# A change to a kernel

A Trainium2 kernel in Tile. Each change is traced through the code before it is run; then its result is given, and at the end why.

## The inputs

From the reference program:

~~~python
D_MODEL = 1024
BATCH = 1
SEQ = 1024
DEPTH = 2
CTX_LEN = 256
GRID_W = 64
EPS = 1e-6
N_MOD = 6
HEAD_DIM = 64
ATTN_WIDTH = D_MODEL // 2
N_HEADS = ATTN_WIDTH // HEAD_DIM
N_KV_HEADS = 2
Q_PER_KV = N_HEADS // N_KV_HEADS
ROPE_THETA = 10000.0
ATTN_BLOCK = 128
SSD_WIDTH = D_MODEL - ATTN_WIDTH
SSD_HEAD_DIM = 64
SSD_HEADS = SSD_WIDTH // SSD_HEAD_DIM
SSD_GROUPS = 2
HEADS_PER_GROUP = SSD_HEADS // SSD_GROUPS
D_STATE = 128
CONV_WIDTH = 5
SSD_CHUNK = 128
D_FF = -(-8 * D_MODEL // (3 * 256)) * 256
Q_DIM = N_HEADS * HEAD_DIM
KV_DIM = N_KV_HEADS * HEAD_DIM
BC_DIM = SSD_GROUPS * D_STATE
XBC_DIM = SSD_WIDTH + 2 * BC_DIM
IN_DIM = Q_DIM + 2 * KV_DIM + SSD_WIDTH + XBC_DIM + SSD_HEADS
IN_SPLITS = (Q_DIM, Q_DIM + KV_DIM, Q_DIM + 2 * KV_DIM, Q_DIM + 2 * KV_DIM + SSD_WIDTH,
             Q_DIM + 2 * KV_DIM + SSD_WIDTH + XBC_DIM)
kernel_name = 'hybrid_attn_ssd_dit_trunk'
_drawn_inputs = setup_inputs
def setup_inputs(seed: int = 0) -> dict:
    key = jax.random.key(seed)
    ks = jax.random.split(key, 24)
    f32 = jnp.float32
    L = DEPTH
    def nrm(k, shape, scale):
        return jax.random.normal(k, shape, f32) * scale
    def gain(k, shape):
        return 1.0 + 0.05 * jax.random.normal(k, shape, f32)
    dt0 = jnp.exp(jax.random.uniform(ks[14], (L, 2, SSD_HEADS), f32, math.log(1e-3), math.log(1e-1)))
    dt_bias = dt0 + jnp.log(-jnp.expm1(-dt0))
    a_log = jnp.log(jax.random.uniform(ks[15], (L, 2, SSD_HEADS), f32, 1.0, 16.0))
    nk = jax.random.split(ks[6], 4)
    return {
        'x': nrm(ks[0], (BATCH, SEQ, D_MODEL), 1.0),
        'c': nrm(ks[1], (BATCH, D_MODEL), 1.0),
        'ctx': nrm(ks[2], (BATCH, CTX_LEN, D_MODEL), 1.0),
        'c_ctx': nrm(ks[3], (D_MODEL,), 1.0),
        'w_mod': nrm(ks[4], (L, D_MODEL, N_MOD * D_MODEL), 0.5 * D_MODEL ** -0.5),
        'b_mod': nrm(ks[5], (L, N_MOD * D_MODEL), 0.02),
        'norm_mix_pre': gain(nk[0], (L, D_MODEL)),
        'norm_mix_post': gain(nk[1], (L, D_MODEL)),
        'norm_ffn_pre': gain(nk[2], (L, D_MODEL)),
        'norm_ffn_post': gain(nk[3], (L, D_MODEL)),
        'w_in': nrm(ks[10], (L, D_MODEL, IN_DIM), D_MODEL ** -0.5),
        'q_norm': gain(ks[11], (L, HEAD_DIM)),
        'k_norm': gain(ks[12], (L, HEAD_DIM)),
        'conv_w': nrm(ks[13], (L, CONV_WIDTH, XBC_DIM), CONV_WIDTH ** -0.5),
        'conv_b': nrm(ks[16], (L, XBC_DIM), 0.02),
        'dt_bias_fwd': dt_bias[:, 0],
        'dt_bias_bwd': dt_bias[:, 1],
        'a_log_fwd': a_log[:, 0],
        'a_log_bwd': a_log[:, 1],
        'd_skip': 1.0 + 0.1 * jax.random.normal(ks[17], (L, SSD_HEADS), f32),
        'ssd_norm': gain(ks[18], (L, SSD_WIDTH)),
        'w_out': nrm(ks[19], (L, D_MODEL, D_MODEL), D_MODEL ** -0.5),
        'w_gate': nrm(ks[20], (L, D_MODEL, D_FF), D_MODEL ** -0.5),
        'w_up': nrm(ks[21], (L, D_MODEL, D_FF), D_MODEL ** -0.5),
        'w_down': nrm(ks[22], (L, D_FF, D_MODEL), D_FF ** -0.5),
    }
def setup_inputs(seed=0):
    import zlib
    import numpy as np
    out = dict(_drawn_inputs(seed))
    spreads = {}
    factors = {'ctx': 5.034,
     'norm_ffn_post': 2.768,
     'q_norm': 8.0,
     'k_norm': 8.0,
     'conv_b': 5.386,
     'd_skip': 3.893,
     'ssd_norm': 2.801}
    for name, (base, spread) in spreads.items():
        noise = np.random.default_rng([zlib.crc32(name.encode()), seed]).standard_normal(out[name].shape)
        drawn = base * np.exp(spread * noise) if base else spread * noise
        out[name] = jnp.asarray(drawn.astype(out[name].dtype))
    for name, factor in factors.items():
        out[name] = (out[name] * factor).astype(out[name].dtype)
    return out
~~~

## The kernel

This version passes the check below. Parts that the changes do not touch are left out, as marked.

~~~python
# ... lines 1 to 3 stand in the diff
import concourse.bacc as bacc
import concourse.tile as tile
from concourse import mybir
F32 = mybir.dt.float32
F32R = mybir.dt.float32r
AF = mybir.ActivationFunctionType
ALU = mybir.AluOpType
AX = mybir.AxisListType
PSUM = bass.MemoryType.PSUM
DRAM = bass.MemoryType.DRAM
P = 128
D = 1024
KT = D // P
CTX = 256
LAT = 1024
TOK = CTX + LAT
NT = TOK // P
NCT = CTX // P
DEPTH = 2
NH = 8
HD = 64
DFF = 2816
NFF = DFF // P
EPS = 1e-6
ROWW = CTX + LAT + 6
XW = ROWW
# ... lines 30 to 39 stand in the diff
    tok = np.arange(LAT)
    row = (tok // 64).astype(np.float32)
    col = (tok % 64).astype(np.float32)
    ang = np.concatenate([row[:, None] * freqs, col[:, None] * freqs], axis=1).astype(np.float64)
    c, s = np.cos(ang).astype(np.float32), np.sin(ang).astype(np.float32)
    rope = np.concatenate([c, c, -s, s], axis=1)
    return np.ascontiguousarray(cst), np.ascontiguousarray(rope)
class Trunk:
    def __init__(self, nc, tc, es, I, out):
        self.nc, self.tc, self.es, self.I, self.out = nc, tc, es, I, out
        pool = lambda name, **kw: es.enter_context(tc.tile_pool(name=name, reuse_waits="tile", **kw))
        self.cst = pool("cst", bufs=1)
        self.raw = pool("raw", bufs=2)
        self.wr = pool("wr", bufs=5)
        self.big = pool("big", bufs=1)
        self.xp = pool("xp", bufs=5)
        self.s2p = pool("s2", bufs=7)
        self.sm = pool("sm", bufs=8)
# ... lines 58 to 68 stand in the diff
        self.junk = self.cst.tile([P, 512], F32, name="junk")
        self.mhalf = self.cst.tile([P, 16], F32, name="mhalf")
        nc.gpsimd.memset(self.mhalf, -0.5)
        d = lambda name, shape: self.dr.tile(shape, F32, name=name)
        self.mod_d = [d(f"mod{l}", [2, 6 * D]) for l in range(DEPTH)]
        self.x_d = [d(f"xs{i}", [TOK, D]) for i in range(2 * DEPTH)]
# ... lines 75 to 81 stand in the diff
        self.cols = {}
    def psw(self):
        return self.psm.tile([P, 512], F32, tag="w", bufs=5, name="ps_w")
    def pss(self):
        return self.psm.tile([P, 512], F32, tag="s", bufs=3, name="ps_s")
    def x(self, dt=F32, n=D):
        t = self.xp.tile([P, XW], F32, tag="x", name="xt")
        return t[:, :n] if dt is F32 else t[:, :n].bitcast(dt)
    def s2(self, dt=F32, n=512):
        t = self.s2p.tile([P, 512], F32, tag="s2", name="s2t")
        return t[:, :n] if dt is F32 else t[:, :n].bitcast(dt)
    def split(self, hi, lo, src, eng=None):
        self.nc.scalar.copy(hi, src)
        (eng or self.nc.vector).tensor_tensor(lo, src, hi.bitcast(F32), op=ALU.subtract)
    RING = 5
    def unit(self, parts, shape, dst=None):
        nc = self.nc
        n = int(np.prod(shape))
        r = self.raw.tile([P, 1024], F32, tag="raw", name="raw_t")
        rv = r[:, :n].rearrange("p (a b) -> p a b", a=shape[0])
        for sl, ap in parts:
            nc.sync.dma_start(rv[:, :, sl], ap)
        w = dst if dst is not None else self.wr.tile([P, 2, 1024], F32R, tag="w", name="w_t")
        self.split(w[:, 0, :n], w[:, 1, :n], r[:, :n], nc.gpsimd)
        return w[:, :, :n].rearrange("p s (a b) -> p s a b", a=shape[0])
    def plan(self):
        I = self.I
        seq = []
        kp = lambda w, a, b: w[:, a:b].rearrange("(k p) n -> p k n", p=P)
        def chunk(l, name, c0, n, extra=None):
            w = I["w_in"][l]
            for i in range(KT // 2):
                rows = w[i * 2 * P:(i + 1) * 2 * P]
                parts = [(slice(0, n), kp(rows, c0, c0 + n))]
                m = n
                if extra:
                    parts.append((slice(n, n + extra[1]), kp(rows, extra[0], extra[0] + extra[1])))
                    m = n + extra[1]
                seq.append(((l, name, i), parts, (2, m)))
        for l in range(DEPTH):
            for ct in range(8):
                c0 = 1280 + ct * P
# ... lines 124 to 140 left out
    def pump(self):
        while self.nemit < len(self.seq):
# ... lines 143 to 145 left out
            key, parts, shape = self.seq[i]
# ... lines 147 to 152 left out
    def mm3(self, out, st, mv, first, last):
        mm = self.nc.tensor.matmul
        mm(out, st[0], mv[0], start=first, stop=False)
        mm(out, st[0], mv[1], start=False, stop=False)
        mm(out, st[1], mv[0], start=False, stop=last)
    def rstd(self, ss, n, w=1):
        nc = self.nc
        r = self.sm.tile([P, 16], F32, tag="rstd", name="rstd_t")[:, :w]
        nc.gpsimd.tensor_scalar(r, ss, 1.0 / n, EPS, op0=ALU.mult, op1=ALU.add)
        nc.gpsimd.tensor_tensor(r, r, self.mhalf[:, :w], op=ALU.pow)
        return r
    def row_rstd(self, parts, n):
        nc = self.nc
        ss = self.sm.tile([P, 4], F32, tag="ss", name="ss_t")
        for i, a in enumerate(parts):
            nc.scalar.activation(self.junk[:, :a.shape[-1]], a, AF.Square, accum_out=ss[:, i:i + 1])
        if len(parts) == 2:
            nc.gpsimd.tensor_tensor(ss[:, 2:3], ss[:, 0:1], ss[:, 1:2], op=ALU.add)
            return self.rstd(ss[:, 2:3], n)
        return self.rstd(ss[:, 0:1], n)
    def silu_c(self):
        nc = self.nc
        ps = self.psw
        c16 = self.cst.tile([16, P], F32, name="c16")
        nc.sync.dma_start(c16[0:8], self.I["c"].rearrange("o (k p) -> (o k) p", p=P))
        nc.sync.dma_start(c16[8:16], self.I["c_ctx"].rearrange("(k p) -> k p", p=P))
        nc.scalar.activation(c16, c16, AF.Silu)
        t = ps()
        nc.tensor.transpose(t[:, 0:16], c16, self.ident[:16, :16])
# ... lines 182 to 233 stand in the diff
        s0 = 3 * which
        rows = self.s2(n=P)
        for i in range(2):
            for v in range(2):
                src = self.mod_d[l][v, (s0 + i) * D:(s0 + i + 1) * D].rearrange("(k p) -> k p", p=P)
                nc.sync.dma_start(rows[16 * i + 8 * v:16 * i + 8 * v + 8], src)
        w = self.I["norm_ffn_pre" if which else "norm_mix_pre"]
        nc.sync.dma_start(rows[32:40], w[l].rearrange("(k p) -> k p", p=P))
        t = ps()
        nc.tensor.transpose(t[:, 0:40], rows[0:40], self.ident[:40, :40])
        cc = self.cst.tile([P, 40], F32, name=f"cols{l}{which}")
        nc.vector.tensor_copy(cc, t[:, 0:40])
        for v in range(2):
            s = cc[:, 16 + 8 * v:24 + 8 * v]
            nc.vector.scalar_tensor_tensor(s, s, 1.0, cc[:, 32:40], op0=ALU.add, op1=ALU.mult)
        self.cols[l, which] = cc
    def prenorm(self, xs, dst, col0, l, which, v):
        nc = self.nc
        ps = self.psw
        cc = self.cols[l, which]
        n = len(xs) * P
        for a in xs:
            r = self.row_rstd([a[:, 0:512], a[:, 512:1024]], D)
            nc.gpsimd.tensor_scalar(a, a, r, 1.0, op0=ALU.mult, op1=ALU.mult)
        for k2 in range(0, KT, 2):
            t = ps()
            h = self.s2()
            for k in range(2):
                kt = k2 + k
                for j, a in enumerate(xs):
                    nc.tensor.transpose(t[:, k * n + j * P:k * n + (j + 1) * P], a[:, kt * P:(kt + 1) * P], self.ident)
            for k in range(2):
                kt = k2 + k
# ... lines 267 to 276 left out
    def hT_alloc(self, which):
        n = CTX if which == "hc" else 512
        return self.big.tile([P, KT, 2, n], F32R, tag=which, name=which)
# ... lines 280 to 286 left out
    def w_tok(self, l, name, m, tiles, proc, filler=None):
        for t in tiles:
            h, o = self.hslice(t)
            p = self.pss()
            for kt in range(KT):
                u = self.U[l, name, kt // 2]
                self.mm3(p[:, :m], (h[:, kt, 0, o:o + P], h[:, kt, 1, o:o + P]), (u[:, 0, kt % 2], u[:, 1, kt % 2]),
                         kt == 0, kt == KT - 1)
                if t == tiles[-1] and kt % 2:
                    self.free(l, name, kt // 2)
            proc(t, p)
            if filler:
                filler()
    def xbc(self, l, filler=None):
        nc, tc = self.nc, self.tc
        ps = self.psw
# ... lines 303 to 324 left out
        def conv(ct, row, ctx):
            o0 = 0 if ctx else 258
            n = ROWW - 4 - o0
            acc = self.x(n=n)
# ... lines 329 to 349 left out
        with tc.tile_pool(name=f"conv{l}", bufs=4, reuse_waits="tile") as self.convp:
# ... lines 351 to 367 left out
    def qk(self, l, t, p, nh, wname):
        nc = self.nc
        n = nh * HD
        pv = p.rearrange("p (h d) -> p h d", d=HD)
        sq = self.junk[:, :n]
        nc.scalar.activation(sq, p, AF.Square)
        ss = self.sm.tile([P, 8], F32, tag="ss8", name="ss8")[:, :nh]
        nc.vector.tensor_reduce(ss, sq.rearrange("p (h d) -> p h d", d=HD), axis=AX.X, op=ALU.add)
        r = self.rstd(ss, HD, nh)
        qn = self.s2(n=n)
        qv = qn.rearrange("p (h d) -> p h d", d=HD)
        nc.vector.tensor_tensor(qv, pv, r.unsqueeze(2).broadcast_to([P, nh, HD]), op=ALU.mult)
        w = self.qkw[l, wname]
        a = self.s2(n=n)
        av = a.rearrange("p (h d) -> p h d", d=HD)
        if t < NCT:
            nc.vector.tensor_tensor(av, qv, w[:, 0:HD].unsqueeze(1).broadcast_to([P, nh, HD]), op=ALU.mult)
            return av
        rt = self.sm.tile([P, 2 * HD], F32, tag="rope", bufs=2, name="rope_t")
        nc.sync.dma_start(rt, self.I["rope"][(t - NCT) * P:(t - NCT + 1) * P, :])
        nc.gpsimd.tensor_tensor(rt, rt, w, op=ALU.mult)
        nc.vector.tensor_tensor(av, qv, rt[:, 0:HD].unsqueeze(1).broadcast_to([P, nh, HD]), op=ALU.mult)
        b = self.s2(n=n)
        bv = b.rearrange("p (h s d) -> p h s d", s=2, d=32)
        sw = qn.rearrange("p (h s d) -> p h s d", s=2, d=32)
        tb = rt[:, HD:].rearrange("p (s d) -> p s d", d=32)
        for s in range(2):
            nc.vector.tensor_tensor(bv[:, :, s], sw[:, :, 1 - s], tb[:, s].unsqueeze(1).broadcast_to([P, nh, 32]), op=ALU.mult)
        nc.vector.tensor_tensor(a, a, b, op=ALU.add)
        return av
    def kv_proc(self, l, t, p):
# ... lines 399 to 413 stand in the diff
        st = self.x(F32R).rearrange("p (h c d) -> p h c d", c=2, d=HD)
        self.split(st[:, :, 0], st[:, :, 1], q)
        o = self.x(F32R)
        for g in range(2):
            pt = self.psw()
            for h in range(4):
# ... lines 420 to 429 stand in the diff
        for nm in ("q_norm", "k_norm"):
            w = self.cst.tile([P, 2 * HD], F32, tag=nm, name=f"{nm}{l}")
            a = self.I[nm][l:l + 1, :]
            nc.sync.dma_start(w[:, 0:64], a.broadcast_to([P, 64]))
            nc.sync.dma_start(w[:, 64:96], a[:, 32:64].broadcast_to([P, 32]))
            nc.sync.dma_start(w[:, 96:128], a[:, 0:32].broadcast_to([P, 32]))
            self.qkw[l, nm] = w
    def ssd_prep(self, l, kv):
        nc = self.nc
        ps = self.psw
        n = NT * 8
        bias = self.sm.tile([P, 16], F32, tag="dtb", bufs=2, name="dtbias")
        A = self.sm.tile([P, 16], F32, tag="dtA", bufs=2, name="dtA")
        self.dsk = kv.tile([P, 8], F32, name="dsk")
        nc.sync.dma_start(self.dsk, self.I["d_skip"][l:l + 1, :].broadcast_to([P, 8]))
        for d, nm in enumerate(("fwd", "bwd")):
            nc.sync.dma_start(bias[:, 8 * d:8 * d + 8], self.I["dt_bias_" + nm][l:l + 1, :].broadcast_to([P, 8]))
            nc.sync.dma_start(A[:, 8 * d:8 * d + 8], self.I["a_log_" + nm][l:l + 1, :].broadcast_to([P, 8]))
        nc.scalar.activation(A, A, AF.Exp)
        u, v, w = self.s2(n=2 * n), self.s2(n=2 * n), self.s2(n=2 * n)
        dt = self.dt = kv.tile([P, 2, NT, 8], F32, name="dt")
        dtf = dt[:].rearrange("p d t h -> p (d t h)")
        bb = lambda a, d: a[:, 8 * d:8 * d + 8].unsqueeze(1).broadcast_to([P, NT, 8])
        v4 = lambda a: a.rearrange("p (d t h) -> p d t h", d=2, h=8)
        for d in range(2):
            nc.vector.tensor_tensor(dt[:, d], self.dt_raw[:], bb(bias, d), op=ALU.add)
        nc.vector.scalar_tensor_tensor(u, dtf, -1.0, dtf, op0=ALU.mult, op1=ALU.max)
        nc.scalar.activation(u, u, AF.Exp, scale=-1.0)
        nc.vector.tensor_scalar(v, u, 2.0, None, op0=ALU.add)
        nc.vector.reciprocal(v, v)
        nc.vector.tensor_tensor(u, u, v, op=ALU.mult)
        nc.vector.tensor_tensor(v, u, u, op=ALU.mult)
        nc.vector.tensor_scalar(w, v, 1.0 / 17.0, 1.0 / 15.0, op0=ALU.mult, op1=ALU.add)
        for m in (13.0, 11.0, 9.0, 7.0, 5.0, 3.0, 1.0):
            nc.vector.tensor_tensor(w, w, v, op=ALU.mult)
            nc.vector.tensor_scalar(w, w, 1.0 / m, None, op0=ALU.add)
        nc.vector.scalar_tensor_tensor(w, u, 2.0, w, op0=ALU.mult, op1=ALU.mult)
        nc.vector.scalar_tensor_tensor(dtf, dtf, 0.0, w, op0=ALU.max, op1=ALU.add)
        for d in range(2):
            nc.vector.scalar_tensor_tensor(v4(u)[:, d], dt[:, d], -1.0, bb(A, d), op0=ALU.mult, op1=ALU.mult)
        ex = self.ex = kv.tile([P, 3, 2, NT, 8], F32, name="ex")
        exf = ex[:].rearrange("p a d t h -> p (a d t h)")
        p = ps()
        for i, m in enumerate((self.m_le, self.m_ge, self.m_gt, self.m_lt, self.ones, self.ones)):
            nc.tensor.matmul(p[:, i * n:(i + 1) * n], m, u[:, (i % 2) * n:(i % 2 + 1) * n], start=True, stop=True)
        nc.scalar.activation(exf, p[:, 0:6 * n], AF.Exp)
        nc.vector.tensor_tensor(ex[:, 1], ex[:, 1], dt[:], op=ALU.mult)
        nc.scalar.activation(v, u, AF.Exp)
        p = ps()
        for d in range(2):
            nc.tensor.transpose(p[:n, d * P:(d + 1) * P], v[:, d * n:(d + 1) * n], self.ident)
        e = self.s2(n=2 * P)
        nc.vector.tensor_copy(e[:n], p[:n, 0:2 * P])
        nc.vector.memset(e[:n, 0:1], 0.0)
# ... lines 484 to 489 stand in the diff
        hb8 = lambda a: a.unsqueeze(2).broadcast_to([P, 8, HD])
        v8 = lambda a: a.rearrange("p (h d) -> p h d", d=HD)
        need = lambda c: l == 0 or c >= NCT
        H = [None, None]
        zero = self.s2()
        nc.gpsimd.memset(zero, 0.0)
        for d in range(2):
            c0 = self.ORDER[d][0]
            if need(c0):
                nc.scalar.dma_start(self.h_d[l][c0, :, d], zero)
        for k in range(NT - 1):
            for d in range(2):
# ... lines 502 to 504 left out
                nc.vector.tensor_tensor(v8(xb[:, 0:512]), v8(xb[:, 0:512]), hb8(self.ex[:, 1, d, c]), op=ALU.mult)
                p = self.psw()
# ... lines 507 to 509 left out
                nxt = self.s2()
                if H[d] is None:
                    nc.scalar.copy(nxt, p)
                else:
                    nc.gpsimd.tensor_tensor(v8(nxt), v8(H[d]), hb8(self.ex[:, 2, d, c]), op=ALU.mult)
                    nc.vector.tensor_tensor(nxt, nxt, p, op=ALU.add)
                H[d] = nxt
# ... lines 517 to 554 stand in the diff
            for d in range(2):
                for g in range(2):
                    nc.tensor.matmul(pi[d][:, g * 256:(g + 1) * 256], bc[:, 2 + g], hin[:, d, g * 256:(g + 1) * 256], start=True, stop=True)
# ... lines 558 to 574 stand in the diff
            for k in range(4):
                nc.tensor.transpose(pt[:, k * P:(k + 1) * P], y[:, k * P:(k + 1) * P], self.ident)
            m = self.x(F32R).rearrange("p (k s n) -> p k s n", k=4, s=2)
# ... lines 578 to 588 stand in the diff
        w = self.x()
        nc.sync.dma_start(g, self.mod_d[l][v:v + 1, sec * D:(sec + 1) * D].broadcast_to([P, D]))
        nc.sync.dma_start(w, self.I[wname][l:l + 1, :].broadcast_to([P, D]))
        nc.gpsimd.tensor_tensor(g, g, w, op=ALU.mult)
        return g
    def postnorm(self, halves, acc, t, grow, src, dst, pool_add=False):
        nc = self.nc
        r = self.row_rstd(halves, D)
        xt = self.x()
        nc.sync.dma_start(xt, self.x_src(src, t))
        for i in range(2):
            s = slice(i * 512, (i + 1) * 512)
            nc.vector.scalar_tensor_tensor(acc[:, s], halves[i], r, grow[:, s], op0=ALU.mult, op1=ALU.mult)
# ... lines 602 to 614 stand in the diff
        wo = [self.U[l, "o", kt] for kt in range(self.RING)]
        for kt in range(self.RING, KT):
            i = kt - self.RING
            dst = hb[:, i * 2048:(i + 1) * 2048].rearrange("p (s n) -> p s n", s=2)
            wo.append(self.unit([(slice(0, 1024), w[kt * P:(kt + 1) * P, :].unsqueeze(1))], (1, 1024), dst))
        tiles = list(range(0 if l == 0 else NCT, NT))
        units = [(t, g, hp) for t in tiles for g in range(2) for hp in range(2)]
        qs, prs, lat = {}, {}, {}
        def load_q(t):
            qs[t] = []
            for c in range(2):
# ... lines 626 to 629 left out
                qs[t].append(q)
        def scores(u):
            t, g, hp = u
            nk = (NCT if t < NCT else NT) * P
            if t not in qs:
                load_q(t)
            pr = []
            for h in range(2):
                hd = 4 * g + 2 * hp + h
                pb = pbuf[count["p"] % 6][:, :nk]
                count["p"] += 1
                st = self.sm.tile([P, 8], F32, tag="att", bufs=12, name="att_st")
                n = 0
                for j in range(0, nk, 512):
# ... lines 644 to 650 stand in the diff
                if n > 1:
                    nmx = st[:, 3:4]
                    nc.vector.tensor_reduce(nmx, st[:, 0:n], axis=AX.X, op=ALU.min)
                nc.scalar.activation(pb, pb, AF.Exp, bias=nmx, scale=-1.0, accum_out=st[:, 4:5])
                nc.vector.reciprocal(st[:, 5:6], st[:, 4:5])
                nc.gpsimd.tensor_scalar(pb, pb, st[:, 5:6], 1.0, op0=ALU.mult, op1=ALU.mult)
                pr.append(pb)
            prs[u] = pr
        def values(u):
            t, g, hp = u
            nk = NCT if t < NCT else NT
            pr = prs.pop(u)
            av = self.psw()[:, 0:256]
            for k2 in range(0, nk, 2):
                tp = self.psw()
# ... lines 666 to 678 stand in the diff
            o = self.s2(n=P)
            for r in range(2):
                nc.vector.tensor_tensor(o[64 * r:64 * r + 64], av[0:64, r * P:(r + 1) * P], lo[0:64, r * P:(r + 1) * P], op=ALU.add)
            ma = mxa[t % 2]
            self.split(ma[:, 2 * g + hp, 0], ma[:, 2 * g + hp, 1], o)
        grow = {}
        def oproj(t):
# ... lines 686 to 688 left out
            ms = self.x(F32R).rearrange("p (k s n) -> p k s n", k=4, s=2)
            nc.gpsimd.dma_start(ms, self.mix_d[l][t].rearrange("p (k s n) -> p k s n", k=4, s=2))
            halves = []
            for n in range(2):
                p = self.psw()
                for kt in range(KT):
                    m = mxa[t % 2][:, kt] if kt < 4 else ms[:, kt - 4]
                    u = wo[kt][:, :, 0, n * 512:(n + 1) * 512]
                    self.mm3(p, (m[:, 0], m[:, 1]), (u[:, 0], u[:, 1]), kt == 0, kt == KT - 1)
                halves.append(p)
            self.postnorm(halves, self.x(), t, grow[v], 2 * l - 1, self.x_d[2 * l][t * P:(t + 1) * P, :])
        scores(units[0])
        for i, u in enumerate(units):
# ... lines 702 to 707 stand in the diff
        for kt in range(self.RING):
            self.free(l, "o", kt)
    def pre_pair(self, span, i, src, l, which):
        nm, t0, n = span
        if i == 0:
            self.hT[nm] = self.hT_alloc(nm)
        t = t0 // P + 2 * i
# ... lines 715 to 717 left out
        self.prenorm(xs, self.hT[nm], t * P - t0, l, which, 1 if nm == "hc" else 0)
# ... lines 719 to 721 left out
    def ffn(self, l, grp, spans, acc, filler=None, done=None):
# ... lines 723 to 725 left out
        def gateup(ff):
            ps = {}
            for kind in "gu":
                u = self.U[l, kind, grp, ff]
                for nm, t0, n in spans:
                    h = self.hT[nm]
                    p = self.psw()
                    for kt in range(KT):
                        self.mm3(p[:, :n], (u[:, 0, kt], u[:, 1, kt]), (h[:, kt, 0, :], h[:, kt, 1, :]), kt == 0, kt == KT - 1)
                    ps[kind, nm] = p
                self.free(l, kind, grp, ff)
            for nm, t0, n in spans:
# ... lines 738 to 740 left out
                hd = self.x(F32R, n=2 * n).rearrange("p (s n) -> p s n", s=2)
# ... lines 742 to 765 left out
        for ff in range(1, NFF):
# ... lines 767 to 769 left out
            if filler:
                filler(ff)
        down([LAST, LAST + 1])
    def finish(self, l, t, acc, pool_add=False):
        v = 1 if t < NCT else 0
        if self.fgrow[0] != (l, v):
            self.fgrow = ((l, v), self.gate_row(l, 5, "norm_ffn_post", v))
        a = acc[t]
        dst = self.x_d[1][t * P:(t + 1) * P, :] if l == 0 else self.out[0, (t - NCT) * P:(t - NCT + 1) * P, :]
        return self.postnorm([a[:, 0:512], a[:, 512:1024]], a, t, self.fgrow[1], 2 * l, dst, pool_add)
    def finish_pair(self, span, i, acc):
# ... lines 781 to 784 left out
        xs = [self.finish(0, t + j, acc) for j in range(2)]
        self.prenorm(xs, self.hT[nm], t * P - t0, 1, 0, 1 if nm == "hc" else 0)
def emit(nc, tc, I, out, dump=None):
    with ExitStack() as es:
        k = Trunk(nc, tc, es, I, out)
        k.hT, k.fgrow = {}, (None, None)
        k.plan()
        SC, SA, SB = k.SPANS
        tiles = list(range(NT))
        step = lambda g: lambda *a: next(g, None)
        k.silu_c()
        k.mod_first()
        k.mod_cols(0, 0)
# ... lines 798 to 824 stand in the diff
                A = lambda t, tag, n: accp.tile([P, D], F32, tag=tag, bufs=n, name="ffn_acc")
                if l == 0:
# ... lines 827 to 842 stand in the diff
                            k.finish_pair(span, i, acc)
                        if ff == 0:
                            accb.update({t: A(t, "acc", 6) for t in range(6, 10)})
                    k.ffn(0, 1, (SB,), accb, fill_b)
                    for i in range(2):
                        k.finish_pair(SB, i, accb)
                else:
                    hc = k.big.tile([P, 4096], F32, tag="hc", name="acc_c")
                    acc = {t: hc[:, (t - 2) * D:(t - 1) * D] if t < 6 else A(t, "acc", 4) for t in range(NCT, NT)}
                    k.pre_span(SA, 2, 1, 1)
                    k.pre_span(SB, 2, 1, 1)
                    k.ffn(1, 0, (SA, SB), acc, None, lambda t: k.finish(1, t, acc, t % 2 == 1))
NAMES = ["x", "c", "ctx", "c_ctx", "w_mod", "b_mod", "norm_mix_pre", "norm_mix_post", "norm_ffn_pre", "norm_ffn_post",
         "w_in", "q_norm", "k_norm", "conv_w", "conv_b", "dt_bias_fwd", "dt_bias_bwd", "a_log_fwd", "a_log_bwd", "d_skip",
         "ssd_norm", "w_out", "w_gate", "w_up", "w_down"]
def kernel(**inputs):
    from concourse.bass_utils import run_bass_kernel_spmd
    nc = bacc.Bacc("TRN2", target_bir_lowering=False, num_devices=1)
    cst, rope = consts()
    arrays, I = {}, {}
    for name in NAMES:
        arrays["in_" + name] = np.ascontiguousarray(inputs[name])
    arrays["in_cst"], arrays["in_rope"] = cst, rope
    for name, a in arrays.items():
        I[name[3:]] = nc.dram_tensor(name, a.shape, mybir.dt.from_np(a.dtype), kind="ExternalInput").ap()
    out = nc.dram_tensor("out_x", (1, LAT, D), F32, kind="ExternalOutput").ap()
    with tile.TileContext(nc, schedule_with_timeline_sim=True) as tc:
        emit(nc, tc, I, out)
    r = run_bass_kernel_spmd(nc, [arrays], core_ids=[0])
    return r.results[0]["out_x"]
~~~

## The check

Each version is built for the chip and then run in the instruction-level simulator with its race detector on. The run must end, and the outputs must be finite and agree with the reference within bounds. A version can fail by a data race, a semaphore race, a deadlock, NaN or inf, wrong values, a read of memory that it has not written, or a refusal by the build. The simulator fills memory that was never written with NaN and refuses most reads of bytes that still belong to an earlier tile. Tile gives a tile its slot at its first write; tiles of one tag take their slots in the order in which the code first writes them, while other ready work may be reordered; a deadlock over slots is found when the kernel is built.

## Change 1, to the kernel above

~~~diff
--- before.py
+++ after.py
@@ -1,3 +1,4 @@
+import itertools
 from contextlib import ExitStack
 import numpy as np
 import concourse.bass as bass
@@ -30,10 +31,10 @@
 def consts():
     i = np.arange(P)
     j, k = i[:, None], i[None, :]
-    sel = np.zeros((P, 32), np.float32)
-    for v in range(2):
-        sel[v::32, v] = 1.0
-    parts = [j == k, j <= k, j > k, j >= k, j < k, np.ones((P, P), bool), sel]
+    pick = np.zeros((P, 2 * NT), np.float32)
+    for n in range(2 * NT):
+        pick[n, n] = pick[32 + n, n] = 1.0
+    parts = [j == k, j <= k, j > k, j >= k, j < k, np.ones((P, P), bool), pick]
     cst = np.concatenate([np.asarray(p, np.float32) for p in parts], axis=1)
     n = np.arange(16, dtype=np.float32)
     freqs = (np.float32(10000.0) ** (-n / np.float32(16))).astype(np.float32)
@@ -58,11 +59,12 @@
         self.psm = es.enter_context(tc.tile_pool(name="psm", bufs=1, space=PSUM, reuse_waits="tile"))
         self.grp = pool("grow", bufs=1)
         self.dr = es.enter_context(tc.tile_pool(name="dr", bufs=1, space=DRAM))
-        c = self.cst.tile([P, 6 * P + 32], F32, name="cst_all")
+        c = self.cst.tile([P, 6 * P + 2 * NT], F32, name="cst_all")
         nc.sync.dma_start(c, I["cst"])
         self.ident = c[:, 0:P]
         self.m_le, self.m_gt, self.m_ge, self.m_lt, self.ones = (c[:, k * P:(k + 1) * P] for k in range(1, 6))
-        self.sel = c[:, 6 * P:6 * P + 32]
+        self.pick = self.cst.tile([64, 2 * NT], F32R, name="pick")
+        nc.vector.tensor_copy(self.pick, c[0:64, 6 * P:6 * P + 2 * NT])
         ir = self.cst.tile([P, P], F32R, name="ident_r")
         nc.vector.tensor_copy(ir, self.ident)
         self.ident_r = ir
@@ -75,7 +77,8 @@
         self.xtok_d = [d(f"xtok{l}", [TOK, 768]) for l in range(DEPTH)]
         self.bc_d = [d(f"bc{l}", [4, P, TOK]) for l in range(DEPTH)]
         self.q_d = [d(f"q{l}", [NT, P, 1024]) for l in range(DEPTH)]
-        self.z_d = [d(f"z{l}", [TOK, 512]) for l in range(DEPTH)]
+        self.k_d = [d(f"k{l}", [P, 2, TOK]) for l in range(DEPTH)]
+        self.v_d = [d(f"v{l}", [NT, P, 256]) for l in range(DEPTH)]
         self.ea_d = [d(f"ea{l}", [2, NT, 8, P]) for l in range(DEPTH)]
         self.h_d = [d(f"hs{l}", [NT, P, 2, 512]) for l in range(DEPTH)]
         self.mix_d = [d(f"mix{l}", [NT, P, 1024]) for l in range(DEPTH)]
@@ -182,52 +185,43 @@
         self.cT = self.cst.tile([P, KT, 32], F32, name="cT")
         nc.vector.memset(self.cT, 0.0)
         nc.vector.tensor_copy(self.cT[:, :, 0:2], t[:, 0:16].rearrange("p (v k) -> p k v", v=2))
-    def mod_half(self, l, sec, h, tiles):
-        nc = self.nc
-        c0 = sec * D + h * 512
-        acc = self.psw()
-        for i in range(KT // 2):
-            r = tiles(i)
-            q, kh = i // 2, i % 2
+    def mod_section(self, l, sec, tiles, ps):
+        nc = self.nc
+        acc = ps()
+        for kt in range(KT):
+            r = tiles(kt)
             for j in range(4):
-                nc.tensor.matmul(acc[32 * j:32 * j + 32, q * 256:(q + 1) * 256], self.cT[:, 4 * kh + j, :], r[:, j], start=kh == 0,
-                                 stop=kh == 1, tile_position=(0, 32 * j))
-            if i < KT // 2 - 1:
+                nc.tensor.matmul(acc[32 * j:32 * j + 32, 0:256], self.cT[:, kt, :], r[:, j * 256:(j + 1) * 256], start=kt == 0,
+                                 stop=kt == KT - 1, tile_position=(0, 32 * j))
+            if kt < KT - 1:
                 yield
-        bm = self.s2()
-        nc.vector.memset(bm[0:32], 0.0)
-        nc.sync.dma_start(bm[0:2], self.I["b_mod"][l:l + 1, c0:c0 + 512].broadcast_to([2, 512]))
-        mp = self.s2()
-        nc.scalar.copy(mp, acc)
-        t = self.psw()
-        nc.tensor.matmul(t[0:32], self.sel, mp, start=True, stop=True, tile_position=(0, 0))
-        nc.vector.tensor_tensor(bm[0:32], bm[0:32], t[0:32], op=ALU.add)
-        nc.scalar.dma_start(self.mod_d[l][:, c0:c0 + 512], bm[0:2])
+        bm = self.s2(n=256)
+        nc.gpsimd.memset(bm, 0.0)
+        for j in range(4):
+            c0 = sec * D + j * 256
+            nc.sync.dma_start(bm[32 * j:32 * j + 2], self.I["b_mod"][l:l + 1, c0:c0 + 256].broadcast_to([2, 256]))
+        nc.vector.tensor_tensor(bm, bm, acc[:, 0:256], op=ALU.add)
+        for j in range(4):
+            nc.sync.dma_start(self.mod_d[l][:, sec * D + j * 256:sec * D + (j + 1) * 256], bm[32 * j:32 * j + 2])
         yield
-    def mod_src(self, l, sec, h, i):
-        c0 = sec * D + h * 512 + (i // 2) * 256
-        r0 = (i % 2) * 4 * P
-        return self.I["w_mod"][l, r0:r0 + 4 * P, c0:c0 + 256].rearrange("(k p) n -> p k n", p=P)
-    def mod_stream(self, l, secs):
+    def mod_src(self, l, sec, kt):
+        return self.I["w_mod"][l, kt * P:(kt + 1) * P, sec * D:(sec + 1) * D]
+    def mod_stream(self, l, secs, ps):
         for sec in secs:
-            for h in range(2):
-                def tiles(i):
-                    r = self.raw.tile([P, 1024], F32, tag="raw", name="raw_m")[:].rearrange("p (k n) -> p k n", k=4)
-                    self.nc.sync.dma_start(r, self.mod_src(l, sec, h, i))
-                    return r
-                yield from self.mod_half(l, sec, h, tiles)
+            def tiles(kt):
+                r = self.raw.tile([P, 1024], F32, tag="raw", name="raw_m")
+                self.nc.sync.dma_start(r, self.mod_src(l, sec, kt))
+                return r
+            yield from self.mod_section(l, sec, tiles, ps)
     def mod_first(self):
         st = {}
         for sec, tag in ((0, "hb"), (1, "ha")):
-            st[sec] = self.big.tile([P, 8192], F32, tag=tag, name="mod_st")
-            for h in range(2):
-                for i in range(4):
-                    o = (4 * h + i) * 1024
-                    self.nc.sync.dma_start(st[sec][:, o:o + 1024].rearrange("p (k n) -> p k n", k=4), self.mod_src(0, sec, h, i))
+            st[sec] = self.big.tile([P, KT, 1024], F32, tag=tag, name="mod_st")
+            for kt in range(KT):
+                self.nc.sync.dma_start(st[sec][:, kt], self.mod_src(0, sec, kt))
         for sec in range(2):
-            for h in range(2):
-                for _ in self.mod_half(0, sec, h, lambda i: st[sec][:, (4 * h + i) * 1024:(4 * h + i + 1) * 1024].rearrange("p (k n) -> p k n", k=4)):
-                    pass
+            for _ in self.mod_section(0, sec, lambda kt: st[sec][:, kt], self.psw):
+                pass
     def mod_cols(self, l, which):
         nc = self.nc
         ps = self.psw
@@ -399,15 +393,19 @@
         nc = self.nc
         nc.vector.tensor_copy(self.dt_raw[:, t, :], p[:, 256:264])
         pv = p[:, 128:256].rearrange("p (g d) -> p g d", d=HD)
-        vh = self.vst[:, t, :, 0:HD]
-        self.split(vh, self.vst[:, t, :, HD:], pv)
+        vs = self.s2(F32R, 256)
+        vv = vs.rearrange("p (g c d) -> p g c d", g=2, c=2)
+        self.split(vv[:, :, 0], vv[:, :, 1], pv)
+        nc.scalar.dma_start(self.v_d[l][t], vs.bitcast(F32))
         k = self.qk(l, t, p[:, 0:128], 2, "k_norm")
         ks = self.s2(F32R, 256).rearrange("p (g c d) -> p g c d", g=2, c=2)
         self.split(ks[:, :, 0], ks[:, :, 1], k)
         pt = self.psw()
         for g in range(2):
             nc.tensor.transpose(pt[:, g * P:(g + 1) * P].bitcast(F32R), ks[:, g].rearrange("p c d -> p (c d)"), self.ident_r)
-        nc.scalar.copy(self.kst[:, :, t * P:(t + 1) * P], pt[:, 0:256].rearrange("p (g n) -> p g n", g=2))
+        ko = self.s2(n=256)
+        nc.scalar.copy(ko, pt[:, 0:256])
+        nc.scalar.dma_start(self.k_d[l][:, :, t * P:(t + 1) * P], ko.rearrange("p (g n) -> p g n", g=2))
     def q_proc(self, l, t, p):
         nc = self.nc
         q = self.qk(l, t, p, NH, "q_norm")
@@ -420,10 +418,6 @@
                 nc.tensor.transpose(pt[:, h * P:(h + 1) * P].bitcast(F32R), st[:, 4 * g + h].rearrange("p c d -> p (c d)"), self.ident_r)
             nc.scalar.copy(o[:, g * 512:(g + 1) * 512], pt)
         nc.scalar.dma_start(self.q_d[l][t], o.bitcast(F32))
-    def z_proc(self, l, t, p):
-        z = self.s2()
-        self.nc.scalar.activation(z, p, AF.Silu)
-        self.nc.scalar.dma_start(self.z_d[l][t * P:(t + 1) * P, :], z)
     def load_qkw(self, l):
         nc = self.nc
         self.qkw = getattr(self, "qkw", {})
@@ -484,6 +478,12 @@
         nc.vector.memset(e[:n, 2 * P - 1:2 * P], 0.0)
         for d in range(2):
             nc.scalar.dma_start(self.ea_d[l][d].rearrange("t h p -> (t h) p"), e[:n, d * P:(d + 1) * P])
+        er = self.x()
+        nc.gpsimd.memset(er[0:64], 0.0)
+        nc.sync.dma_start(er[0:2 * NT], self.ea_d[l].rearrange("d t h p -> (d t) (h p)"))
+        self.eaT = kv.tile([64, 1024], F32R, name="eaT")
+        nc.scalar.copy(self.eaT, er[0:64])
+        nc.vector.tensor_tensor(self.eaT[32:32 + 2 * NT], er[0:2 * NT], self.eaT[0:2 * NT].bitcast(F32), op=ALU.subtract)
     ORDER = (tuple(range(NT)), (1, 0) + tuple(range(NT - 1, 1, -1)))
     def ssd_states(self, l):
         nc = self.nc
@@ -517,38 +517,35 @@
                 if need(cn):
                     nc.scalar.dma_start(self.h_d[l][cn, :, d], nxt)
             yield
-    def ssd(self, l):
-        nc = self.nc
-        hc = self.big.tile([P, 4096], F32, tag="hc", name="ssd_c")
-        ha = self.big.tile([P, 8192], F32, tag="ha", name="ssd_a")
-        bufs = [hc[:, i * 1024:(i + 1) * 1024] for i in range(4)]
-        bufs += [ha[:, i * 1024:(i + 1) * 1024] for i in range(8)]
+    def ssd(self, l, lp):
+        nc = self.nc
         hb8 = lambda a: a.unsqueeze(2).broadcast_to([P, 8, HD])
         v8 = lambda a: a.rearrange("p (h d) -> p h d", d=HD)
         nrm = self.grp.tile([P, D], F32, tag="grow", name="ssd_nrm")[:, 0:512]
         nc.sync.dma_start(nrm, self.I["ssd_norm"][l:l + 1, :].broadcast_to([P, 512]))
         def decays(c):
-            i0 = 4 * (c % 3)
-            ea, L = bufs[i0:i0 + 2], bufs[i0 + 2:i0 + 4]
+            L = [lp.tile([P, 1024], F32, tag="L", bufs=4, name="ssd_L") for d in range(2)]
             for d in range(2):
-                nc.sync.dma_start(ea[d], self.ea_d[l][d:d + 1, c].rearrange("o h p -> o (h p)").broadcast_to([P, 1024]))
                 nc.gpsimd.affine_select(L[d].rearrange("p (h n) -> p h n", h=8), self.dt[:, d, c].unsqueeze(2).broadcast_to([P, 8, P]),
                                         pattern=[[0, 8], [1, P]], compare_op=ALU.is_equal, fill=0.0, base=0, channel_multiplier=-1)
-            nc.vector.tensor_tensor_scan(L[0], ea[0], L[0], 0.0, op0=ALU.mult, op1=ALU.add)
-            nc.vector.tensor_tensor_scan(L[1][:, ::-1], ea[1][:, ::-1], L[1][:, ::-1], 0.0, op0=ALU.mult, op1=ALU.add)
+                i = d * NT + c
+                for h in range(2):
+                    ea = self.pss()
+                    nc.tensor.matmul(ea, self.pick[:, i:i + 1].broadcast_to([64, P]), self.eaT[:, h * 512:(h + 1) * 512], start=True, stop=True)
+                    Lh = L[d][:, h * 512:(h + 1) * 512]
+                    if d:
+                        Lh, ea = Lh[:, ::-1], ea[:, ::-1]
+                    nc.vector.tensor_tensor_scan(Lh, ea, Lh, 0.0, op0=ALU.mult, op1=ALU.add)
             nc.gpsimd.tensor_tensor(L[0], L[0], L[1], op=ALU.add)
             return L[0]
         def chunk(c, W):
-            bx = self.x()
+            bx, hin = self.x(), self.x().rearrange("p (d n) -> p d n", d=2)
             bc = bx[:, 0:512].rearrange("p (a n) -> p a n", a=4)
             xt = bx[:, 512:1024]
             nc.sync.dma_start(bc, self.bc_d[l][:, :, c * P:(c + 1) * P].rearrange("a p n -> p a n"))
             nc.sync.dma_start(xt, self.xtok_d[l][c * P:(c + 1) * P, 0:512])
-            hin = self.x().rearrange("p (d n) -> p d n", d=2)
             nc.sync.dma_start(hin, self.h_d[l][c])
-            z = self.s2()
-            nc.sync.dma_start(z, self.z_d[l][c * P:(c + 1) * P, :])
-            pg = self.pss()
+            pg = self.psw()
             for g in range(2):
                 nc.tensor.matmul(pg[:, g * P:(g + 1) * P], bc[:, g], bc[:, 2 + g], start=True, stop=True)
             pi = [self.psw(), self.psw()]
@@ -558,17 +555,20 @@
             v4 = lambda a: a.rearrange("p (g h n) -> p g h n", g=2, h=4)
             nc.vector.tensor_tensor(v4(W), v4(W), pg[:, 0:256].rearrange("p (g n) -> p g n", g=2).unsqueeze(2).broadcast_to([P, 2, 4, P]),
                                     op=ALU.mult)
-            py = self.pss()
+            py = self.psw()
             for h in range(8):
                 nc.tensor.matmul(py[:, h * HD:(h + 1) * HD], W[:, h * P:(h + 1) * P], xt[:, h * HD:(h + 1) * HD], start=True, stop=True)
             y, y2 = self.s2(), self.s2()
             nc.vector.tensor_tensor(v8(y), v8(pi[0]), hb8(self.ex[:, 0, 0, c]), op=ALU.mult)
             nc.vector.tensor_tensor(v8(y2), v8(pi[1]), hb8(self.ex[:, 0, 1, c]), op=ALU.mult)
+            return py, y, y2, xt
+        def finish(c, py, y, y2, xt):
             nc.gpsimd.tensor_tensor(y2, y2, y, op=ALU.add)
-            nc.gpsimd.tensor_tensor(v8(y), v8(xt), hb8(self.dsk[:]), op=ALU.mult)
+            for h in range(8):
+                nc.scalar.activation(y[:, h * HD:(h + 1) * HD], xt[:, h * HD:(h + 1) * HD], AF.Copy, scale=self.dsk[:, h:h + 1])
             nc.gpsimd.tensor_tensor(y, y, y2, op=ALU.add)
             nc.vector.tensor_tensor(y, y, py, op=ALU.add)
-            nc.vector.tensor_tensor(y, y, z, op=ALU.mult)
+            nc.vector.tensor_tensor(y, y, zs.pop(c), op=ALU.mult)
             r = self.row_rstd([y], 512)
             nc.vector.scalar_tensor_tensor(y, y, r, nrm, op0=ALU.mult, op1=ALU.mult)
             pt = self.psw()
@@ -578,11 +578,21 @@
             self.split(m[:, :, 0], m[:, :, 1], pt.rearrange("p (k n) -> p k n", k=4))
             nc.scalar.dma_start(self.mix_d[l][c].rearrange("p (k s n) -> p k s n", k=4, s=2), m.bitcast(F32))
         cs = list(range(0 if l == 0 else NCT, NT))
+        zs, mid = {}, {}
+        def gate(t, p):
+            zs[t] = self.s2()
+            nc.scalar.activation(zs[t], p, AF.Silu)
         Ws = {cs[0]: decays(cs[0])}
-        for i, c in enumerate(cs):
-            if i + 1 < len(cs):
-                Ws[cs[i + 1]] = decays(cs[i + 1])
-            chunk(c, Ws.pop(c))
+        def steps():
+            for i in range(len(cs) + 1):
+                if i + 1 < len(cs):
+                    Ws[cs[i + 1]] = decays(cs[i + 1])
+                if i < len(cs):
+                    mid[i] = chunk(cs[i], Ws.pop(cs[i]))
+                if i:
+                    finish(cs[i - 1], *mid.pop(i - 1))
+                yield
+        return gate, steps()
     def gate_row(self, l, sec, wname, v):
         nc = self.nc
         g = self.grp.tile([P, D], F32, tag="grow", name="gate_row")
@@ -602,13 +612,18 @@
         (nc.gpsimd if pool_add else nc.vector).tensor_tensor(xt, xt, acc, op=ALU.add)
         nc.scalar.dma_start(dst, xt)
         return xt
-    def attention(self, l):
+    def attention(self, l, atp, filler=None):
         nc = self.nc
         ha = self.big.tile([P, 8192], F32, tag="ha", name="att_a")
         hb = self.big.tile([P, 8192], F32R, tag="hb", name="att_b")
         hc = self.big.tile([P, 4096], F32R, tag="hc", name="att_c")
         pbuf = [ha[:, i * TOK:(i + 1) * TOK] for i in range(6)]
-        ptb = [hc[:, i * 1024:(i + 1) * 1024].rearrange("p (s n) -> p s n", s=2) for i in range(4)]
+        kst = hc[:, 0:2 * TOK].rearrange("p (g n) -> p g n", g=2)
+        vst = atp.tile([P, NT, 2, P], F32R, name="vst")
+        nc.gpsimd.dma_start(kst, self.k_d[l])
+        nc.gpsimd.dma_start(vst.rearrange("p t g n -> p t (g n)"), self.v_d[l].rearrange("t p n -> p t n"))
+        ptb = [hc[:, 3072:4096]] + [atp.tile([P, 1024], F32R, name=f"att_pt{i}") for i in range(2)]
+        ptb = [a.rearrange("p (s n) -> p s n", s=2) for a in ptb]
         mxa = [hb[:, 6144 + i * 1024:7168 + i * 1024].rearrange("p (k s n) -> p k s n", k=4, s=2) for i in range(2)]
         count = {"p": 0, "t": 0}
         w = self.I["w_out"][l]
@@ -644,7 +659,7 @@
                     m = min(512, nk - j)
                     s = self.pss()
                     for c in range(2):
-                        nc.tensor.matmul(s[:, :m], qs[t][c][:, hd], self.kst[:, g, j:j + m], start=c == 0, stop=c == 1)
+                        nc.tensor.matmul(s[:, :m], qs[t][c][:, hd], kst[:, g, j:j + m], start=c == 0, stop=c == 1)
                     nc.vector.tensor_scalar(pb[:, j:j + m], s[:, :m], -0.125, None, op0=ALU.mult, op1=ALU.min, accum_out=st[:, n:n + 1])
                     n += 1
                 nmx = st[:, 0:1]
@@ -666,13 +681,13 @@
                 for k in range(2):
                     for h in range(2):
                         nc.tensor.transpose(tp[:, (2 * k + h) * P:(2 * k + h + 1) * P], pr[h][:, (k2 + k) * P:(k2 + k + 1) * P], self.ident)
-                pt = ptb[count["t"] % 4]
+                pt = ptb[count["t"] % 3]
                 count["t"] += 1
                 self.split(pt[:, 0], pt[:, 1], tp)
                 for k in range(2):
                     for c in range(2):
                         kt = k2 + k
-                        nc.tensor.matmul(av, self.vst[:, kt, g], pt[:, c, k * 256:(k + 1) * 256], start=kt == 0 and c == 0,
+                        nc.tensor.matmul(av, vst[:, kt, g], pt[:, c, k * 256:(k + 1) * 256], start=kt == 0 and c == 0,
                                          stop=kt == nk - 1 and c == 1)
             lo = self.s2(n=256)
             nc.scalar.copy(lo[0:64], av[64:128])
@@ -702,6 +717,8 @@
             if i + 1 < len(units):
                 scores(units[i + 1])
             values(u)
+            if filler:
+                filler()
             if i % 4 == 3 and i > 3:
                 oproj(tiles[i // 4 - 1])
         oproj(tiles[-1])
@@ -798,27 +815,34 @@
         k.pump()
         for span in k.SPANS:
             k.pre_span(span, -1, 0, 0)
+        def drain(*gs):
+            for g in gs:
+                for _ in g:
+                    pass
         for l in range(DEPTH):
-            ms = k.mod_stream(0, (2, 3, 4, 5)) if l == 0 else iter(())
+            ms = k.mod_stream(0, (2, 3, 4), k.psw) if l == 0 else iter(())
             k.load_qkw(l)
             k.xbc(l, step(ms))
             with tc.tile_pool(name=f"kv{l}", bufs=1, reuse_waits="tile") as kv:
-                k.kst = kv.tile([P, 2, TOK], F32R, name="kst")
-                k.vst = kv.tile([P, NT, 2, P], F32R, name="vst")
                 k.dt_raw = kv.tile([P, NT, 8], F32, name="dt_raw")
                 qt = tiles if l == 0 else tiles[NCT:]
                 k.w_tok(l, "kv", 264, tiles, lambda t, p: k.kv_proc(l, t, p), step(ms))
                 k.ssd_prep(l, kv)
                 st = k.ssd_states(l)
-                both = lambda: (next(ms, None), next(st, None))
-                k.w_tok(l, "q", 512, qt, lambda t, p: k.q_proc(l, t, p), both)
-                k.w_tok(l, "z", 512, qt, lambda t, p: k.z_proc(l, t, p), both)
-                for g in (ms, st):
-                    for _ in g:
-                        pass
+                k.w_tok(l, "q", 512, qt, lambda t, p: k.q_proc(l, t, p), lambda: (next(ms, None), next(st, None)))
+                drain(ms, st)
+                gate, ss = k.ssd(l, kv)
+                k.w_tok(l, "z", 512, qt, gate, step(ss))
+                drain(ss)
                 k.mod_cols(l, 1)
-                k.ssd(l)
-                k.attention(l)
+            with tc.tile_pool(name=f"att{l}", bufs=1, reuse_waits="tile") as atp:
+                if l == 0:
+                    m1 = itertools.chain(k.mod_stream(0, (5,), k.pss), k.mod_stream(1, range(6), k.pss))
+                    k.attention(l, atp, lambda: (next(m1, None), next(m1, None)))
+                    drain(m1)
+                    k.mod_cols(1, 0)
+                else:
+                    k.attention(l, atp)
             if dump and dump(k, l):
                 return
             with tc.tile_pool(name=f"acc{l}", bufs=1, reuse_waits="tile") as accp:
@@ -827,16 +851,10 @@
                     acc = {t: A(t, "acc", 6) for t in range(6)}
                     k.pre_span(SC, 0, 0, 1)
                     k.pre_span(SA, 0, 0, 1)
-                    m1 = k.mod_stream(1, range(6))
                     def fill_a(ff):
                         if ff in (3, 6):
                             k.pre_pair(SB, ff // 3 - 1, 0, 0, 1)
-                        for _ in range(2 if ff < 18 else 4):
-                            next(m1, None)
                     k.ffn(0, 0, (SC, SA), acc, fill_a)
-                    for _ in m1:
-                        pass
-                    k.mod_cols(1, 0)
                     accb = {}
                     def fill_b(ff):
                         for span, i in {0: ((SC, 0), (SA, 0)), 1: ((SA, 1),)}.get(ff, ()):
~~~

### Trace

1. Hunks in order.
- `itertools`; `pick` [128, 20] replaces `sel`; `self.pick` F32R [64, 20].
- `k_d` [128, 2, 1280] and `v_d` [10, 128, 256] replace `z_d`.
- `mod_section`: one PSUM tile over 8 kt, four column tiles, `bm` of tag s2.
- `kv_proc`: K, V go to DRAM through `ko`, `vs`; `z_proc` removed.
- `ssd_prep`: `er` (tag x), `eaT` [64, 1024] in kv.
- `ssd`: tag L bufs 4; `ea` by matmul into pss; `pg`, `py` move to tag w; `chunk`/`finish` one step apart; `gate` fills `zs` (s2).
- `attention`: `kst` in hc, `vst`, two `att_pt` in atp, `ptb` ring 3, filler.
- `emit`: SSD interleaved with the z projection; mod streams on pss inside attention; kv closes before att.

2. Constants. `parts` gives 6*128 + 20 = 788 columns, as in `c`. Column n has ones at rows n and 32+n, at most row 51 < 64. VectorE writes `self.pick` from the DMA-written `c`.

3. `eaT`. `er[0:64]` is zeroed, then rows 0..19 get `ea_d` as (d t) by (h p), 20 x 1024. The ScalarE copy writes all 64 rows: hi in 0..19, zeros elsewhere. The subtract reads `er[0:20]` and `eaT[0:20]`, both starting at partition 0, and writes 32..51. Two SBUF inputs must share a start partition, which they do. With i = d*10 + c, for example d=1, c=9: i=19, rows 19 and 51 sum to hi + lo. Rows 20..31 and 52..63 are zeros times zeros, so no NaN enters.

4. The scans. Each 512 half holds four heads. Does restarting at 0.0 lose a carry? `memset(e[:n, 0:1], 0.0)` zeroes the forward factor at position 0 of every head and `memset(e[:n, 2 * P - 1:2 * P], 0.0)` the backward factor at position 127, so no carry crossed a head before either. One input is PSUM (`ea`), one SBUF (`Lh`): within the one-PSUM-input limit for VectorE. The stationary operand is a zero-step broadcast of 128 columns over 64 partitions; the Trainium skill does not say whether that is refused.

5. Tag w, 5 slots, first-write order. chunk(i): pg, pi0, pi1, py; finish(i-1): pt. Step 0 takes four slots. Step 1: pg(1) takes the fifth; pg(0), pi(0) have all readers inside chunk(0), so pi0(1), pi1(1), py(1) reuse them. py(0) lives until `y + py` in finish(0). pt(0) comes after that read. At most py(i-1) plus four are live: 5, which fits.

6. Tags x and L. x: chunk writes bx, hin; finish writes m; bx(i) lives to finish(i) through `xt`. Order bx0, hin0, bx1, hin1, m0, bx2: at bx2 only bx1 is held by later code, so 5 suffice. L: decays(i+1) precedes chunk(i); W(i) plus two new tiles is 3 of 4.

7. Tag s2, 7 slots. Order in `w_tok`: `proc(t, p)` writes z(t), then `filler()` runs step i, writing y(i), y2(i). All three of tile i live until finish(i) in step i+1.
- t0: z0, y0, y20: 3 live.
- t1: z1, y1, y21: 6 live; finish(0) frees 3.
- middle and last trips: same peak of 6; the final step i = len(cs) runs in `drain(ss)`.
One slot is spare. The states generator is drained first, so `H` holds nothing. `zs.pop(c)` finds c, since gate(c) ran a trip earlier; `qt` equals `cs` on both layers.

8. Tag grow, 1 slot. `nrm` is now written at `k.ssd(l, kv)` and read last in the final finish; the next `gate_row` lies in attention, later. `ms` sections 2, 3, 4 are drained before `mod_cols(l, 1)` reads sections 3, 4; oproj reads section 2 and `finish` section 5, both written earlier.

9. `mod_section`. j = 0..3 write quadrant j of one bank, columns 0:256, with `start=kt == 0`. The Trainium skill, page "PSUM — Partial Sum Buffer", states that a first matmul clears bits per bank and written quadrant, so the four groups stay independent. All use row tile 0. `acc[:, 0:256]` is fully written, as `cT` has 32 columns; rows 32j, 32j+1 hold v=0,1 for columns sec*1024 + 256j. The mapping agrees with `mod_d`.

10. pss in attention, 3 slots. Filler makes two yields per unit; a section is 8 yields, so `acc` lives across four units. 7 sections = 56 yields = 28 of 40 units. `scores` for latent tiles: j = 0, 512, 1024; each `s` is released by its own `tensor_scalar`, so two slots rotate while `acc` holds one. Does a later `s` need acc's slot? The slot comes from the free pool at first write, and an earlier `s` always frees without acc. The raw tag: `wo` units are staged before the loop, each `raw_m` is freed by its four matmuls. Whether `pump` stages units meanwhile sits in lines left out.

11. K and V. `v_d` receives hi/lo as (g c d), 256 wide, matching the old `vst[:, t, g]` of 64 hi + 64 lo. All 10 tiles are written on both layers. `kst` is hc[0:2560], `ptb[0]` hc[3072:4096], disjoint. Loading F32 into F32R is a cast; the Trainium skill, page "DMA: Bandwidth & Descriptors", ties that to GpSimd, and both loads use `nc.gpsimd.dma_start`. `ko` is an fp32 copy of already rounded values. DRAM pool tiles carry Tile's dependencies from store to load.

12. SBUF per partition. Old kv: kst 10240 + vst 10240 + dt_raw 320 + dsk 32 + dt 640 + ex 1920 = 23392 B. New kv: 2912 + eaT 4096 + L 4*4096 = 23392 B, equal. att pool: 10240 + 2*4096 = 18432 B, smaller. cst: c shrinks 48 B, pick adds 80 B. The total cannot be formed; growth is tens of bytes.

13. Tags ha, hb, hc. `ssd` no longer takes hc/ha, so the z matmuls may read `hT` while SSD runs; attention's tiles get each of those slots after the last matmul that reads the `hT` tile in it. `finish`: `y2 + y` reads y before the eight ScalarE Copy writes, ordered by Tile. The Copy carries a [128, 1] pointer scale from `dsk`, an operand form ACTIVATE takes. `self.junk` sharing is serialised.

14. Weighing. No traced line gives a fault. Remaining exposure is builder acceptance of the broadcast stationary operand and the reversed PSUM scan operand, which the printed lines cannot settle. The riskiest new access is `py` held across a step in tag w with all 5 slots used; `nc.vector.tensor_tensor(y, y, py, op=ALU.add)` precedes the write of `pt` and closes it. The forecast is a pass.

Verdict before the run: it passes the check (chance of passing: 62 in 100).

### Result

The version passed the check.

## Why change 1 passed

A near version read memory that it had not written, or went out of bounds:

~~~text
RuntimeError: Attempt to read data for sbuf tensor xt_2272 (id: 264) accessed memory that's potentially conflicting with
  - xt_1355 (line 91, 
~~~

From that version to this one:

~~~diff
--- before.py
+++ after.py
@@ -480,8 +480,8 @@
             nc.scalar.dma_start(self.ea_d[l][d].rearrange("t h p -> (t h) p"), e[:n, d * P:(d + 1) * P])
         er = self.x()
+        nc.gpsimd.memset(er[0:64], 0.0)
         nc.sync.dma_start(er[0:2 * NT], self.ea_d[l].rearrange("d t h p -> (d t) (h p)"))
         self.eaT = kv.tile([64, 1024], F32R, name="eaT")
-        nc.vector.tensor_scalar(self.eaT, er[0:64], 0.0, None, op0=ALU.mult)
-        nc.scalar.copy(self.eaT[0:2 * NT], er[0:2 * NT])
+        nc.scalar.copy(self.eaT, er[0:64])
         nc.vector.tensor_tensor(self.eaT[32:32 + 2 * NT], er[0:2 * NT], self.eaT[0:2 * NT].bitcast(F32), op=ALU.subtract)
     ORDER = (tuple(range(NT)), (1, 0) + tuple(range(NT - 1, 1, -1)))
~~~

The most fragile new access is the fill of `eaT`. `er = self.x()` takes a reused slot of tag x, and the DMA writes only `er[0:2 * NT]`, rows 0 to 19. `nc.scalar.copy(self.eaT, er[0:64])` reads 64 rows. `nc.gpsimd.memset(er[0:64], 0.0)` writes rows 20 to 63 under the new tile's name before that read, and Tile orders memset, DMA and copy. The matmul with `self.pick` contracts over all 64 rows of `eaT`, so the rows `pick` does not select must hold finite values. After the subtract fills rows 32 to 51, rows 20 to 31 and 52 to 63 are zeros.

The near version had no memset and cleared `eaT` with `tensor_scalar(self.eaT, er[0:64], 0.0, None, op0=ALU.mult)`. That instruction reads rows 20 to 63 of `er`, which nothing had written. The message reports a read of `xt_2272` conflicting with `xt_1355`, both named by `name="xt"` in `x`. The message names no instruction, but `er` is the only tile of tag x that the differing lines touch, which points to `er` and an earlier owner of its slot. The deciding rule is the check's: most reads of bytes that still belong to an earlier tile are refused, this `tensor_scalar`'s among them. On a chip (not run) the multiply by 0.0 would clear finite leftovers but keep a NaN or turn an inf into one.

The trace in hindsight. Step 3 decided it: it found `er[0:64]` zeroed before the 64-row copy. Step 14 ranked `py` as the riskiest access instead. Step 7 holds: `step(ss)` runs step i at trip i, so finish(i-1) precedes z(i+1) and the peak is 6 of 7 slots. The result settles that the build accepts the broadcast stationary operand and the reversed PSUM scan operand; the chip is not run. Step 10 rested on left-out `pump` lines.

To carry over. When a change fills a tile from a shared tag by a DMA over fewer partitions than a later instruction reads, check that a write under the new tile's name covers the remaining partitions first. Multiplying those partitions by 0.0 is still a read of them.
